# A change to a kernel

A Trainium2 kernel in raw Bass. Each change is traced through the code before it is run; then its result is given, and at the end why.

## The inputs

From the reference program:

~~~python
D_MODEL = 1024
BATCH = 1
SEQ = 512
DEPTH = 1
MIX_WIDTH = D_MODEL
CONV_WIDTH = MIX_WIDTH // 2
CONV_GROUPS = 8
CONV_K = 3
MLSTM_HEADS = 4
MLSTM_V_DIM = (MIX_WIDTH - CONV_WIDTH) // MLSTM_HEADS
MLSTM_QK_DIM = MLSTM_V_DIM // 2
CHUNK = 128
D_FF = 2816
FFN_RESIDUAL_SCALE = 0.5
EPS = 1e-6
NEG_INF = -1e30
IN_SIZES = (CONV_WIDTH, CONV_WIDTH, CONV_WIDTH,
            MLSTM_HEADS * MLSTM_QK_DIM, MLSTM_HEADS * MLSTM_QK_DIM,
            MLSTM_HEADS * MLSTM_V_DIM, MLSTM_HEADS * MLSTM_V_DIM,
            2 * MLSTM_HEADS, 2 * MLSTM_HEADS)
W_IN_COLS = sum(IN_SIZES)
N_HEADS = 16
HEAD_DIM = D_MODEL // N_HEADS
D_ATTN = N_HEADS * HEAD_DIM
BLOCK_Q = 128
SB_SCALE = HEAD_DIM ** -0.5
POOL_WINDOWS = (2, 4, 8, 16)
N_POOL_GROUPS = len(POOL_WINDOWS)
D_POOL = D_MODEL
POOL_GROUP_DIM = D_POOL // N_POOL_GROUPS
SPLITS = (D_ATTN, D_ATTN, D_ATTN, D_ATTN, D_POOL, D_POOL, D_MODEL, D_MODEL)
IN_COLS = sum(SPLITS)
_drawn_inputs = setup_inputs
def setup_inputs(seed=0):
    out = dict(first_inputs(seed))
    for name, value in second_inputs(seed + 1).items():
        if name != "x":
            out[name + "_2"] = value
    return out
def setup_inputs(seed=0):
    import zlib
    import numpy as np
    out = dict(_drawn_inputs(seed))
    spreads = {}
    factors = {'conv_b': 4.475,
     'gate_i_bias': 8.0,
     'mlstm_norm': 3.189,
     'norm_ffn2_post': 3.614,
     'norm_gain_2': 8.0,
     'b_ada_2': 8.0,
     'pool_scale_2': 8.0}
    for name, (base, spread) in spreads.items():
        noise = np.random.default_rng([zlib.crc32(name.encode()), seed]).standard_normal(out[name].shape)
        drawn = base * np.exp(spread * noise) if base else spread * noise
        out[name] = __import__('jax').numpy.asarray(drawn.astype(out[name].dtype))
    for name, factor in factors.items():
        out[name] = (out[name] * factor).astype(out[name].dtype)
    return out
~~~

## The kernel

This version passes the check below. Parts that the changes do not touch are left out, as marked.

~~~python
import concourse.bass as bass
from concourse import mybir
from contextlib import ExitStack
fp32 = mybir.dt.float32
f32r = mybir.dt.float32r
bf16 = mybir.dt.bfloat16
ALU = mybir.AluOpType
ACT = mybir.ActivationFunctionType
AX = mybir.AxisListType
P = 128
T = 512
TB = T // P
D = 1024
KD = D // P
FF = 2816
KF = FF // P
SLOT = 2048
CB = SLOT // KD
EPS = 1e-6
NEG = -1e30
ORDER = [7, 6, 5, 4, 0, 1, 2, 3]
PAIR = [6, 4, 0, 2]
COLS = slice(0, T // 2), slice(T // 2, T)
HEADS = 4
DK = 64
DV = 128
CONV = 512
QO, KO, VO, OO, GO = 3 * CONV, 3 * CONV + 256, 3 * CONV + 512, 3 * CONV + 1024, 3 * CONV + 1536
PAIRS = 8
WINDOWS = (2, 4, 8, 16)
ZSCALE = 0.125
NFI = 2 * FF // CB
NFO = KF // 2
S_F1I = 0
S_F1O = S_F1I + NFI
S_MIX = S_F1O + NFO
S_MO = S_MIX + 12
S_F2I = S_MO + 4
S_F2O = S_F2I + NFI
S_ATT = S_F2O + NFO
S_POOL = S_ATT + 2 * PAIRS
S_FIN = S_POOL + 9
S_OUT = S_FIN + 16
# ... lines 44 to 51 stand in the diff
                   4: [("mm", 0, 0, 1), ("S", 0, 1, 1), ("div", 0, 0, 1)], 5: [("S", 0, 1, 2), ("prep", 0, 1, 0)], 6: [("S", 0, 1, 3)],
                   7: [("prep", 0, 1, 1), ("weigh", 0, 1, 0)]}),
         (1, "qk", {0: [("weigh", 0, 1, 1)], 2: [("mm", 0, 1, 0), ("div", 0, 1, 0)], 4: [("mm", 0, 1, 1), ("div", 0, 1, 1)],
                    5: [("hn", 0, 0)], 6: [("hn", 0, 1)]}),
         (1, "v", {0: [("hx", 0, 0), ("hx", 0, 1)], 5: [("S", 1, 0, 0), ("S", 1, 0, 1)],
                   6: [("S", 1, 0, 2), ("hy", 0, 0), ("prep", 1, 0, 0)],
                   7: [("S", 1, 0, 3), ("hy", 0, 1), ("prep", 1, 0, 1)]}),
         (0, "hc", {0: [("weigh", 1, 0, 0), ("weigh", 1, 0, 1)], 1: [("hz", 0, 0), ("hz", 0, 1)], 2: [("vt", 1, 0), ("vt", 1, 1)],
                    4: [("mm", 1, 0, 0), ("S", 1, 1, 0), ("div", 1, 0, 0)], 5: [("S", 1, 1, 1)], 6: [("mm", 1, 0, 1), ("S", 1, 1, 2), ("div", 1, 0, 1)],
                    7: [("S", 1, 1, 3), ("prep", 1, 1, 0)]}),
         (0, "bg", {0: [("prep", 1, 1, 1), ("weigh", 1, 1, 0)], 1: [("weigh", 1, 1, 1)], 3: [("mm", 1, 1, 0), ("div", 1, 1, 0)],
                    4: [("conv", 0)], 6: [("mm", 1, 1, 1), ("div", 1, 1, 1), ("hn", 1, 0)], 7: [("hn", 1, 1)]}),
         (1, "o", {2: [("hx", 1, 0), ("hx", 1, 1)], 6: [("hy", 1, 0)], 7: [("hy", 1, 1)]}),
# ... lines 65 to 71 stand in the diff
        for step in during[k]:
            if step[0] in ("S", "cols", "vt", "hy"):
                WORK[step] = len(WORK) + 1
MIX_OUT = (0, 2, 3, 1)
MIX_READ = {entry[:2]: n + 1 for n, entry in enumerate(MIXER)}
ATT_PE = {0: [("Q", 0, 0), ("Q", 0, 1), ("PV", 1), ("V",)], 1: [("Q", 0, 2)], 2: [("Q", 0, 3)], 4: [("T", 0, 0), ("Q", 1, 0)],
          5: [("T", 0, 1)], 7: [("Q", 1, 1), ("T", 0, 2), ("Q", 1, 2)], 8: [("T", 0, 3)], 9: [("Q", 1, 3)],
          10: [("PV", 0), ("T", 1, 0)], 12: [("T", 1, 1)], 13: [("T", 1, 2)], 15: [("T", 1, 3)]}
ATT_ACT = {0: [("v2",), ("Q", 0, 0), ("sum", 1), ("Q", 0, 1), ("hi", 0, 0), ("V",)], 1: [("Q", 0, 2)], 2: [("Q", 0, 3), ("gah",)],
           4: [("T", 0, 0), ("hi", 0, 1), ("Q", 1, 0)], 5: [("T", 0, 1)], 7: [("T", 0, 2), ("sz",), ("Q", 1, 1)],
           8: [("T", 0, 3), ("Q", 1, 2)], 9: [("Q", 1, 3), ("k own",), ("hi", 1, 0)], 10: [("T", 1, 0), ("hi", 1, 1)],
           12: [("T", 1, 1), ("q own",), ("sum", 0)], 13: [("T", 1, 2), ("k other",)], 15: [("T", 1, 3)]}
ATT_DVE = {0: [("Q", 0, 0), ("sum", 1), ("gate",), ("Q", 0, 1), ("lo", 0, 0), ("V",)], 1: [("Q", 0, 2)],
           4: [("T", 0, 0), ("Q", 0, 3)], 5: [("T", 0, 1), ("lo", 0, 1), ("Q", 1, 0)], 7: [("T", 0, 2), ("zs",), ("Q", 1, 1)],
           8: [("T", 0, 3), ("Q", 1, 2)], 9: [("Q", 1, 3), ("gal",)], 10: [("T", 1, 0), ("lo", 1, 0)],
           12: [("T", 1, 1), ("k low",), ("sum", 0)], 13: [("T", 1, 2), ("q low",)], 15: [("T", 1, 3), ("lo", 1, 1)]}
ATT_LATE = ("PV", 1), ("sum", 1), ("gate",), ("gah",), ("gal",)
class Chain:
    def __init__(self, engine, sem):
        self.engine, self.sem, self.base, self.n, self.i, self.per = engine, sem, 0, 0, None, 0
    def enter(self, i, per, start=0):
        self.base, self.n, self.i, self.per = self.base + self.n - start * per, 0, i, per
    def leave(self, end):
        assert self.n == self.per, self.n
        self.base, self.n, self.i = self.base + end * self.per, 0, None
    def link(self, instruction):
        self.n += 1
        at = self.base + self.n
        if self.i is not None:
            at = self.i * self.per + at
        instruction.then_inc(self.sem, 1)
        self.engine.wait_ge(self.sem, at)
def program(nc, a, out):
    with ExitStack() as ctx:
        keep = ctx
        def sb(name, shape, dt=fp32, where=None):
            return (where or keep).enter_context(nc.sbuf_tensor(name, shape, dt))
        def sem(name):
            return ctx.enter_context(nc.semaphore(name))
        xT = sb("xT", [P, KD, T])
        ah = sb("ah", [P, KD, T], f32r)
        al = sb("al", [P, KD, T], f32r)
        raw = [sb(f"raw{i}", [P, SLOT]) for i in range(2)]
        wh = [sb(f"wh{i}", [P, SLOT], f32r) for i in range(2)]
        wl = [sb(f"wl{i}", [P, SLOT], f32r) for i in range(2)]
        sq = sb("sq", [P, 2, T])
        rstd = sb("rstd", [P, T])
        r4 = sb("r4", [P, TB])
        acc = sb("acc", [P, T])
        scrap = sb("scrap", [P, 4])
        tt = sb("tt", [P, 2, T])
        ident = sb("ident", [P, P])
        ones = sb("ones", [P, P])
        maskF = sb("maskF", [P, P])
        maskB = sb("maskB", [P, P])
        identb = sb("identb", [P, P], bf16)
        maskS = sb("maskS", [P, P], bf16)
        zero1 = sb("zero1", [P, 1])
        par_rows = sb("par_rows", [P, P])
        par = sb("par", [P, P])
        gbias = sb("gbias", [P, 1])
        gw = sb("gw", [P, KD, 16])
        sc = sb("sc", [P, KD])
        mod = sb("mod", [P, 24])
        gmod = sb("gmod", [P, KD])
        cT = sb("cT", [P, 2, TB, 64])
        d4 = sb("d4", [P, 2, TB // 2])
        h4 = sb("h4", [P, HEADS, TB])
        invc = sb("invc", [P, 4, 16])
        h7 = sb("h7", [P, T])
        room = sb("room", [P, 32])
        with ExitStack() as phase:
            hid = sb("hid", [P, KF, T], where=phase)
            sg = sb("sg", [P, 2, T], where=phase)
            gt = sb("gt", [P, 2, T], where=phase)
            rh = sb("rh", [P, 2, 2, T], f32r, where=phase)
            rl = sb("rl", [P, 2, 2, T], f32r, where=phase)
            ada_raw = sb("ada_raw", [P, KD, P], where=phase)
            ada = sb("ada", [P, 3 * D], where=phase)
        with ExitStack() as phase:
# ... lines 152 to 180 left out
                k2m = sb("k2m", [P, 2, T], f32r, where=inner)
# ... lines 182 to 237 left out
        sc_done, ada_in, ada_step, ada_mm, mod_done = sem("sc_done"), sem("ada_in"), sem("ada_step"), sem("ada_mm"), sem("mod_done")
# ... lines 239 to 244 left out
        pf_done, so_done = sem("pf_done"), sem("so_done")
# ... lines 246 to 265 left out
        for name, rows in vectors:
            col[name] = n_par
            n_par += rows
        def pcol(name, k):
            return par[:, col[name] + k:col[name] + k + 1]
        def load_vectors(engine, names, loaded):
            for name, rows in names:
                at = col[name]
                engine.dma_start(par_rows[at:at + rows, :], flat(a[name]).rearrange("(r p) -> r p", p=P)).then_inc(loaded, 16)
# ... lines 275 to 331 left out
        def _(sp):
# ... lines 333 to 367 left out
            for j, (p, kind, _) in enumerate(MIXER):
                n = S_MIX + j
# ... lines 370 to 372 left out
                else:
                    c0 = {"v": VO, "o": OO, "cg": CONV, "hc": 2 * CONV, "bg": 0}[kind] + CB * p
# ... lines 375 to 408 left out
        double = {S_MIX + j for j, s in enumerate(MIXER) if s[1] == "qk"} | set(range(S_ATT, S_POOL + 2))
# ... lines 410 to 413 left out
        def _(pool):
# ... lines 415 to 455 left out
            with pool.Fori(0, 3 * KD) as j:
# ... lines 457 to 463 left out
                nc.gpsimd.tensor_tensor(ada[:, bass.ds(j * P, P)], ada_raw[:, 0, :], ada_raw[:, 1, :],
# ... lines 465 to 471 left out
            pool.wait_ge(slot_used, S_MIX)
# ... lines 473 to 498 left out
        def _(act):
            chain = Chain(act, act_self)
            load_vectors(act, vectors[:9], par_in)
            def hi(n, i=0):
                step = landed[n] - landed[n - 2] if n >= 2 else 16
                act.wait_ge(raw_full[n % 2], i * step + landed[n])
                if n >= 2:
                    act.wait_ge(slot_used, i * 2 + (n - 1))
                nc.scalar.activation(wh[n % 2][:], raw[n % 2][:], ACT.Copy).then_inc(hi_done, 1)
# ... lines 508 to 541 left out
            def carry_over(stage, last, gain, x_stage, pre_gain):
# ... lines 543 to 573 left out
                read_out(1, 1)
                spread_copy(0)
                high(0, 0)
                squared(1, 2)
                read_out(1, 2)
                high(0, 1)
                squared(1, 3)
                read_out(1, 3)
                high(0, 2)
                high(0, 3)
                root(stage, 1)
                hi(last + 2)
                spread_copy(1)
                for q in range(4):
                    high(1, q)
            def post_norm(stage, o, last):
                load_root(o)
                def ready(j, k):
                    if k == 7:
                        act.wait_ge(h7_done, o + 1)
                    else:
                        act.wait_ge(*whole(o, last, j))
                squares(stage, ready, banks=True)
                root(stage)
            def ffn(f, stage, base_in, base_out):
                def unit(j, i=0):
                    act.wait_ge(hid_ready, i * 2 + (f * NFO + j + 1))
                    if j >= 2:
                        act.wait_ge(slot_used, i * 2 + (base_out + j - 1))
                    nc.scalar.activation(rh[:, j % 2, :, :], hid[:, bass.ds(i * 4 + 2 * j, 2), :], ACT.Copy).then_inc(rhi_done, 1)
                def pair(i, units=()):
                    hi(base_in + 2, i)
                    if isinstance(i, int) and i == 0:
                        root(stage)
                    for j in units:
                        unit(j)
                    act.wait_ge(gt_done, i + (f * NFO + 1))
                    nc.scalar.activation(sg[:], gt[:], ACT.Silu).then_inc(silu_done, 1)
                    hi(base_in + 3, i)
                pair(0)
                with act.Fori(1, NFO - 1) as i:
                    pair(i)
                pair(NFO - 1, (0, 1))
                with act.Fori(0, 4) as i:
                    for j in range(2):
                        hi(base_out + j + 2, i)
                        unit(j + 2, i)
                hi(base_out + 10)
                unit(10)
                hi(base_out + 11)
            act.wait_ge(const_done, 1)
            nc.scalar.activation(scrap[:, 0:1], zero1[:], ACT.Copy)
            for j, k in list(enumerate(ORDER))[X_DVE:]:
                act.wait_ge(xt_mm, j + 1)
                nc.scalar.activation(xT[:, k, :], ps[:, k, :], ACT.Copy).then_inc(x_act, 1)
            act.wait_ge(raw_first, 16)
            nc.scalar.activation(wh[0][:, FIRST], raw[0][:, FIRST], ACT.Copy).then_inc(hi_first, 1)
            act.wait_ge(par_ready, 1)
            act.wait_ge(x_act, KD - X_DVE)
            def other_half():
                act.wait_ge(raw_full[0], landed[0])
                nc.scalar.activation(wh[0][:, OTHER], raw[0][:, OTHER], ACT.Copy).then_inc(hi_done, 1)
            scaled_hi("norm_ffn1_pre", between=other_half)
            hi(1)
            squares(0, lambda j, k: None)
            nc.scalar.activation(sc[:], par[:, col["c_2"]:col["c_2"] + KD], ACT.Silu).then_inc(sc_done, 1)
            act.wait_ge(const_done, 1)
            load_root(3)
            ffn(0, 0, S_F1I, S_F1O)
            act.wait_ge(gpad, 1)
            act.wait_ge(gates_in, 16 * 5)
            for q in range(4):
                last = nc.scalar.activation(gh[:, :, 32 * q:32 * q + HEADS], gw[:, :, HEADS * q:HEADS * q + HEADS], ACT.Copy)
            last.then_inc(gw_hi, 1)
            carry_over(1, S_MIX - 1, "norm_ffn1_post", 1, "norm_mix_pre")
            squares(2, lambda j, k: None)
            def from_work(step, target, view=None):
                act.wait_ge(wk_mm, WORK[step])
                source = ps[:, 4 + WORK[step] % 2, :]
                nc.scalar.activation(target, source if view is None else view(source), ACT.Copy).then_inc(wk_free, 1)
# ... lines 654 to 659 stand in the diff
                    act.wait_ge(abs_done, 1)
                    chain.link(nc.scalar.activation(lrow, lrow, ACT.Exp))
                    nc.scalar.activation(lrow, lrow, ACT.Ln, bias=1.0).then_inc(ln_done, 1)
                elif kind == "rows" and step[0] == 2:
                    act.wait_ge(rows_done, 1)
                    nc.scalar.activation(erow[:], erow[:], ACT.Exp).then_inc(erow_done, 1)
                elif kind == "cols":
                    from_work(("cols",), cT[:], lambda s: s.rearrange("p (w b r) -> p w b r", b=TB, r=64))
                elif kind == "S":
                    act.wait_ge(p_ready, 4 * step[0] + 2 * step[1])
                    from_work((kind, *step), Sx[:, step[2], :])
                elif kind == "vt":
                    act.wait_ge(u_mm, 4 * step[0])
                    from_work((kind, *step), vS[:, step[1], :, 0:P], lambda s: s.rearrange("p (b d) -> p b d", d=P))
                elif kind == "prep":
                    p, h, d = step
                    u, row = 4 * p + 2 * h + d, 32 * d + 2 * p + h
                    if u >= 2:
                        act.wait_ge(u_mm, u - 1)
                    act.wait_ge(dg_done, u + 1)
                    act.wait_ge(wk_free, WORK[("cols",)])
                    for b in range(TB):
                        bias = cT[:, 0, b, row:row + 1]
                        t0, t1 = ((b + 1) * P, T) if d == 0 else (0, b * P)
                        if t1 > t0:
                            nc.scalar.activation(E[:, u % 2, b, t0:t1], Mb[:, 2 * h + d, t0:t1], ACT.Exp, bias=bias, scale=-1.0)
                        last = nc.scalar.activation(E[:, u % 2, b, b * P:(b + 1) * P], dg[:, b, :], ACT.Exp, bias=bias)
                    last.then_inc(E_done, 1)
                elif kind == "hn":
                    head = 2 * step[0] + step[1]
                    act.wait_ge(hr_done, head + 1)
                    nc.scalar.activation(h4[:, head, :], h4[:, head, :], ACT.Sqrt).then_inc(hsr_done, 1)
                elif kind == "hy":
                    from_work((kind, *step), tt[:, step[1], :])
                elif kind == "split":
                    unit = MIX_OUT[step[0]]
                    act.wait_ge(u_mm, 8)
                    act.wait_ge(*(evacuated[0, "bg"] if step[0] == 0 else (y_done, 2)))
                    nc.scalar.activation(yh[:, step[0], :, :], y_unit[unit], ACT.Copy).then_inc(rhi_done, 1)
            for n, (p, what, during) in enumerate(MIXER):
                b = 2 * (n % 2) if n else 6
                for k in range(KD):
                    if k == 3 and n and MIXER[n - 1][1] != "qk":
                        hi(S_MIX + n + 1)
# ... lines 704 to 710 stand in the diff
                        nc.scalar.activation(q2m[HALF[h], h, :], qS[HALF[h], :], ACT.Copy)
                    last = nc.scalar.activation(q2m[HALF[1], 0, :], qS[HALF[0], :], ACT.Copy)
                    last = nc.scalar.activation(q2m[HALF[0], 1, :], qS[HALF[1], :], ACT.Copy)
                    last.then_inc(qk_hi, 1)
                elif what == "o":
                    act.wait_ge(*evacuated[p, what])
                    nc.scalar.activation(sgo[:, 2 * p:2 * p + 2, :], sgo[:, 2 * p:2 * p + 2, :], ACT.Sigmoid).then_inc(so_done, 1)
            act.wait_ge(slot_used, S_MO)
            act.wait_ge(y_done, 4)
            nc.scalar.activation(ah[:, 0:2, :], y_unit[3], ACT.Copy).then_inc(rhi_done, 1)
            hi(S_MO + 1)
            act.wait_ge(*evacuated[1, "bg"])
            nc.scalar.activation(ah[:, 2:4, :], y_unit[1], ACT.Copy).then_inc(rhi_done, 1)
            hi(S_MO + 2)
            hi(S_MO + 3)
            hi(S_MO + 4)
            carry_over(3, S_F2I - 1, "norm_mix_post", 2, "norm_ffn2_pre")
            squares(4, lambda j, k: None)
            ffn(1, 4, S_F2I, S_F2O)
            post_norm(5, 2, S_ATT - 1)
            pre_norm(6, 3, 3, shift=True)
            hi(S_ATT + 1)
            act.wait_ge(att_init, 1)
            def att_step(step, r):
                kind, h = step[0], step[1] if len(step) > 1 else 0
                if kind == "Q":
                    i = step[2]
                    idx, n = 4 * h + i, (i + 1) * P
                    act.wait_ge(q_mm, r * 8 + (idx + 1))
                    act.wait_ge(w_done, r * 8 + max(idx - 1, 0))
                    nc.scalar.activation(g1[:, idx % 2, 0:n], ps[:, 4 + idx % 2, 0:n], ACT.Sigmoid, scale=-1.0)
                    nc.scalar.activation(be[:, idx % 2, 0:n], ps[:, 4 + idx % 2, 0:n], ACT.Sigmoid).then_inc(sig_done, 1)
                elif kind == "V":
                    act.wait_ge(v_mm, r + 1)
                    act.wait_ge(pv_mm, r * 2)
                    bank = ps[:, 6, :].rearrange("p (b d) -> p b d", d=P)
                    for e in range(2):
                        last = nc.scalar.activation(vph[:, e, :, HALF[e]], bank[:, :, HALF[e]], ACT.Copy)
                    last.then_inc(vhi_done, 1)
                    for e in range(2):
                        last = nc.scalar.activation(vp[:, e, :, HALF[e]], bank[:, :, HALF[e]], ACT.Copy)
                    last.then_inc(vp_done, 1)
                elif kind == "sum":
                    act.wait_ge(pv_mm, r * 2 + 1 if h == 0 else r * 2)
                    nc.scalar.activation(pvl[HALF[h], :], ps[HALF[1 - h], 7, :], ACT.Copy).then_inc(pv_low, 1)
                elif kind == "T":
                    i = step[2]
                    idx = 4 * h + i
                    act.wait_ge(t_mm, r * 8 + (idx + 1))
                    act.wait_ge(pv_mm, r * 2 + h)
                    nc.scalar.activation(wTh[:, 0:i + 1, i * P:(i + 1) * P],
                                         ps[:, 6, 0:(i + 1) * P].rearrange("p (b t) -> p b t", t=P), ACT.Copy).then_inc(thi_done, 1)
                elif kind == "gah":
                    act.wait_ge(ga_done, r)
                    nc.scalar.activation(gah[:, r - 1:r, :] if isinstance(r, int) else gah[:, bass.ds(act.snap(r - 1), 1), :],
                                         ga[:].unsqueeze(1), ACT.Copy).then_inc(gah_done, 1)
                elif kind == "hi":
                    if isinstance(r, int) and r == PAIRS - 1:
                        hi_half(S_POOL + h + 1, step[2])
                    else:
                        hi_half(S_ATT + h + 3, step[2], r)
                elif kind == "v2":
                    act.wait_ge(slot_used, r * 2 + (S_ATT + 2))
                    nc.scalar.activation(v2[:], ps[:, 2, :], ACT.Copy).then_inc(ve_done, 1)
                elif kind == "sz":
                    act.wait_ge(slot_used, r * 2 + (S_ATT + 2))
                    act.wait_ge(zs_done, r)
                    nc.scalar.activation(sz[:], ps[:, 3, :], ACT.Sigmoid).then_inc(sz_done, 1)
                elif kind == "k own":
                    read_k(r + 1)
                elif kind == "q own":
                    read_q(r + 1)
                elif kind == "k other":
                    read_k_other(r + 1)
            def hi_half(n, half, i=0):
                at = (OTHER, FIRST)[half]
                if half == 0:
                    act.wait_ge(raw_full[n % 2], i * (landed[n] - landed[n - 2]) + landed[n])
                    act.wait_ge(slot_used, i * 2 + (n - 1))
                nc.scalar.activation(wh[n % 2][:, at], raw[n % 2][:, at], ACT.Copy).then_inc(hi_done if half else hi_front, 1)
            def read_k(i):
# ... lines 792 to 818 left out
            hi(S_ATT + 2)
# ... lines 820 to 841 left out
            hi(S_POOL + 3)
# ... lines 843 to 848 left out
            for j in range(3, 8):
                hi(S_POOL + j + 1)
# ... lines 851 to 854 left out
            hi(S_FIN)
# ... lines 856 to 858 left out
            hi(S_FIN + 1)
# ... lines 860 to 885 left out
            for j in range(2):
                hi(S_OUT + j + 2)
# ... lines 888 to 898 left out
        def _(dve):
# ... lines 900 to 903 left out
            def variance(stage, bank, spread=True):
# ... lines 905 to 907 left out
                dve.wait_ge(*((rb_done if spread else rstd_done), NORM[stage] + 1))
# ... lines 909 to 935 left out
            def carry_over(stage, last, gain, x_stage, pre, pre_gain, early):
# ... lines 937 to 942 left out
                def normed(h, q):
# ... lines 944 to 949 left out
                    spread = ps[:, (7, 5)[h], COLS[0]] if q == 0 else rstd[:, COLS[h]]
                    target = by_pair(tt[:, q % 2, :])
                    if n == 4:
                        nc.vector.tensor_tensor(target[:, 0, :], gained_of(o, 1, 6), spread, ALU.mult)
                        nc.vector.scalar_tensor_tensor(target[:, 1, :], h7[:, COLS[0]], pcol(gain, 7), spread, ALU.mult, ALU.mult).then_inc(t_done, 1)
                    else:
                        nc.vector.tensor_tensor(target, gained_pair(o, h, q), spread.unsqueeze(1).to_broadcast([P, 2, T // 2]),
# ... lines 957 to 1089 left out
            carry_over(1, S_MIX - 1, "norm_ffn1_post", 1, 1, "norm_mix_pre", early=False)
            add_squares(2)
            def mixer_step(kind, *step):
                if kind == "ada":
                    dve.wait_ge(ada_mm, 1)
# ... lines 1095 to 1097 left out
                elif kind == "spread":
# ... lines 1099 to 1101 left out
                elif kind == "rows" and step[0] == 0:
# ... lines 1103 to 1106 left out
                elif kind == "rows" and step[0] == 1:
# ... lines 1108 to 1124 left out
                    dve.wait_ge(E_done, u)
                    mask = (maskF, maskB)[d]
                    nc.vector.scalar_tensor_tensor(dg, Mb[:, 2 * h + d, :].rearrange("p (b t) -> p b t", t=P), -1.0,
                                                   mask[:].unsqueeze(1).to_broadcast([P, TB, P]), ALU.mult, ALU.add).then_inc(dg_done, 1)
                elif kind == "weigh":
                    p, h, d = step
                    u = 4 * p + 2 * h + d
                    dve.wait_ge(E_done, u + 1)
                    dve.wait_ge(wk_free, WORK["S", p, h, TB - 1])
                    for b in range(TB):
                        t0, t1 = span(d, b)
                        last = nc.vector.tensor_tensor(E[:, u % 2, b, t0:t1], E[:, u % 2, b, t0:t1], Sx[:, b, t0:t1], ALU.mult)
                    last.then_inc(p_ready, 1)
                elif kind == "div":
                    p, h, d = step
                    u, row = 4 * p + 2 * h + d, 32 * d + 2 * p + h
                    dve.wait_ge(u_mm, u + 1)
                    blocks = ps[:, 6:8, 0:2 * (DV + 1)].rearrange("p w (b d) -> p w b d", d=DV + 1)
                    den, numer = blocks[:, :, :, DV], blocks[:, :, :, 0:DV]
                    each = d4[:].unsqueeze(3).to_broadcast([P, 2, 2, DV])
                    chain.link(nc.vector.tensor_tensor(d4[:], den, cT[:, 1, :, row].rearrange("p (w b) -> p w b", w=2), ALU.max))
                    chain.link(nc.vector.scalar_tensor_tensor(d4[:], den, -1.0, d4[:], ALU.mult, ALU.max))
                    chain.link(nc.vector.reciprocal(d4[:], d4[:]))
                    target = hs[:, h, :].rearrange("p (w b d) -> p w b d", w=2, d=DV)
                    if d == 0:
                        nc.vector.tensor_tensor(target, numer, each, ALU.mult).then_inc(h_done, 1)
                    else:
                        chain.link(nc.vector.tensor_tensor(dt_[:].rearrange("p (w b d) -> p w b d", w=2, d=DV), numer, each, ALU.mult))
                        nc.vector.tensor_tensor(hs[:, h, :], hs[:, h, :], dt_[:], ALU.add).then_inc(h_done, 1)
                    dve.wait_ge(h_done, u + 1)
                elif kind == "hn":
                    p, h = step
                    mean = h4[:, 2 * p + h, :]
                    chain.link(nc.vector.tensor_tensor(dt_[:], hs[:, h, :], hs[:, h, :], ALU.mult))
                    chain.link(nc.vector.tensor_reduce(mean, dt_[:].rearrange("p (b d) -> p b d", d=DV), AX.X, ALU.add))
                    chain.link(nc.vector.tensor_scalar(mean, mean, 1.0 / DV, EPS, ALU.mult, ALU.add))
                    nc.vector.reciprocal(mean, mean).then_inc(hr_done, 1)
                elif kind == "hx":
                    p, h = step
                    head = 2 * p + h
                    dve.wait_ge(hsr_done, head + 1)
                    target = hs[:, h, :].rearrange("p (b d) -> p b d", d=DV)
                    nc.vector.tensor_tensor(target, target, h4[:, head, :].unsqueeze(2).to_broadcast([P, TB, DV]), ALU.mult).then_inc(hn_done, 1)
                elif kind == "hz":
                    p, h = step
                    head = 2 * p + h
                    dve.wait_ge(wk_free, WORK["hy", p, h])
                    dve.wait_ge(so_done, p + 1)
                    nc.vector.scalar_tensor_tensor((yA, yB)[p][:, 2 + h, :], tt[:, h, :], pcol("mlstm_norm", head), sgo[:, head, :],
                                                   ALU.mult, ALU.mult).then_inc(y_done, 1)
                elif kind == "conv":
                    p = step[0]
                    dve.wait_ge(*evacuated[p, "hc"])
                    dve.wait_ge(wk_free, WORK["S", 1, 1, TB - 1])
                    for tap in (1, 0, 2):
                        for c in range(2):
                            w = pcol("conv_w", 4 * tap + 2 * p + c)
                            if tap == 1:
                                last = nc.vector.tensor_scalar(ct[:, c, :], ux[:, c, 1:T + 1], w, pcol("conv_b", 2 * p + c), ALU.mult, ALU.add)
                            else:
                                last = nc.vector.scalar_tensor_tensor(ct[:, c, :], ux[:, c, tap:tap + T], w, ct[:, c, :], ALU.mult, ALU.add)
                        chain.link(last)
                    chain.link(nc.vector.tensor_tensor(ct[:], ct[:], rstd[:].unsqueeze(1).to_broadcast([P, 2, T]), ALU.mult))
                elif kind == "split":
                    unit = MIX_OUT[step[0]]
                    dve.wait_ge(rhi_done, R_MO + step[0] + 1)
                    nc.vector.tensor_tensor(yl[:, step[0], :, :], y_unit[unit], yh[:, step[0], :, :].bitcast(fp32),
                                            ALU.subtract).then_inc(rlo_done, 1)
            for n, (p, what, during) in enumerate(MIXER):
                b = 2 * (n % 2) if n else 6
                for k in range(KD):
                    if k == 3 and n and MIXER[n - 1][1] != "qk":
                        lo(S_MIX + n + 1)
                    for step in during.get(k, ()):
                        mixer_step(*step)
                dve.wait_ge(slot_used, S_MIX + n + 1)
                sums, r2 = ps[:, b:b + 2, :], rstd[:].unsqueeze(1).to_broadcast([P, 2, T])
                if what == "qk":
                    if p:
                        dve.wait_ge(wk_free, WORK["S", 0, 1, TB - 1])
# ... lines 1205 to 1210 stand in the diff
                        own, other = HALF[h], HALF[1 - h]
                        nc.vector.tensor_tensor(k2m[other, h, :], kS[own, :], k2m[own, h, :].bitcast(fp32), ALU.subtract)
                        last = nc.vector.tensor_tensor(ql[own, h, :], qS[own, :], q2m[own, h, :].bitcast(fp32), ALU.subtract)
                    last.then_inc(qk_lo, 1)
                elif what == "v":
                    if p:
                        dve.wait_ge(wk_free, WORK["vt", 0, 1])
                    nc.vector.tensor_tensor(vT[:], sums, r2, ALU.mult).then_inc(pf_done, 1)
                elif what == "o":
                    nc.vector.tensor_tensor(sgo[:, 2 * p:2 * p + 2, :], sums, r2, ALU.mult).then_inc(pf_done, 1)
                elif what == "cg":
                    if p:
                        dve.wait_ge(*evacuated[0, "hc"])
                    nc.vector.tensor_tensor(cgS[:], sums, rsq.unsqueeze(1).to_broadcast([P, 2, T]), ALU.mult).then_inc(pf_done, 1)
                elif what == "hc":
                    dve.wait_ge(*evacuated[p, "cg"])
                    dve.wait_ge(edges, 1)
                    nc.vector.tensor_tensor(ux[:, :, 1:T + 1], cgS[:], sums, ALU.mult).then_inc(pf_done, 1)
                elif what == "bg":
                    nc.vector.tensor_tensor((yA, yB)[p][:, 0:2, :], ct[:], sums, ALU.mult).then_inc(pf_done, 1)
            for j in range(2):
                unit = MIX_OUT[2 + j]
                dve.wait_ge(rhi_done, R_MO + j + 3)
                nc.vector.tensor_tensor(al[:, 2 * j:2 * j + 2, :], y_unit[unit], ah[:, 2 * j:2 * j + 2, :].bitcast(fp32),
                                        ALU.subtract).then_inc(rlo_done, 1)
                lo(S_MO + j + 1)
            lo(S_MO + 3)
            lo(S_MO + 4)
            carry_over(3, S_F2I - 1, "norm_mix_post", 2, 2, "norm_ffn2_pre", early=True)
            add_squares(4)
            ffn(1, 4, S_F2I, S_F2O)
            post_norm(5, 2, S_ATT - 1, "norm_ffn2_post", 3)
            pre_norm(6, 3, lambda k: gmod[:, k:k + 1], shift=True)
            lo(S_ATT + 1)
            dve.wait_ge(att_init, 1)
            def att_step(step, r):
                kind, h = step[0], step[1] if len(step) > 1 else 0
                if kind == "Q":
                    i = step[2]
                    idx, n = 4 * h + i, (i + 1) * P
                    dve.wait_ge(sig_done, r * 8 + (idx + 1))
                    at = gc_at(i)
                    chain.link(nc.vector.tensor_tensor_scan(Gc[:, at:at + n][:, ::-1], g1[:, idx % 2, 0:n][:, ::-1],
                                                            zero1[:].to_broadcast([P, n]), 1.0, ALU.mult, ALU.add))
                    if not isinstance(r, int) or r * 8 + idx > 3:
                        dve.wait_ge(t_mm, r * 8 + (idx - 3))
                    nc.vector.tensor_tensor(wt_of(i), be[:, idx % 2, 0:n], Gc[:, at + 1:at + n + 1], ALU.mult).then_inc(w_done, 1)
                elif kind == "V":
                    dve.wait_ge(vhi_done, r + 1)
                    dve.wait_ge(vp_done, r + 1)
                    bank = ps[:, 6, :].rearrange("p (b d) -> p b d", d=P)
                    for e in range(2):
                        last = nc.vector.tensor_tensor(vp[:, e, :, HALF[1 - e]], bank[:, :, HALF[e]], vph[:, e, :, HALF[e]].bitcast(fp32), ALU.subtract)
                    last.then_inc(vlo_done, 1)
                elif kind == "sum":
                    dve.wait_ge(pv_low, r * 2 + 1 if h == 0 else r * 2)
                    if h == 0:
                        dve.wait_ge(gah_done, r)
                        dve.wait_ge(gal_done, r)
                    nc.vector.tensor_tensor(ga[HALF[h], :], ps[HALF[h], 7, :], pvl[HALF[h], :], ALU.add).then_inc(pv_sum, 1)
                elif kind == "T":
                    i = step[2]
                    idx = 4 * h + i
                    dve.wait_ge(thi_done, r * 8 + (idx + 1))
                    place = (slice(None), slice(0, i + 1), slice(i * P, (i + 1) * P))
                    nc.vector.tensor_tensor(wTl[place], ps[:, 6, 0:(i + 1) * P].rearrange("p (b t) -> p b t", t=P),
                                            wTh[place].bitcast(fp32), ALU.subtract).then_inc(tlo_done, 1)
                elif kind == "gate":
                    dve.wait_ge(pv_sum, r * 2)
                    dve.wait_ge(zs_done, r)
                    nc.vector.tensor_tensor(ga[:], ga[:], zs[:], ALU.mult).then_inc(ga_done, 1)
                elif kind == "gal":
                    one = slice(r - 1, r) if isinstance(r, int) else bass.ds(dve.snap(r - 1), 1)
                    dve.wait_ge(gah_done, r)
                    nc.vector.tensor_tensor(gal[:, one, :], ga[:].unsqueeze(1), gah[:, one, :].bitcast(fp32), ALU.subtract).then_inc(gal_done, 1)
                elif kind == "zs":
                    dve.wait_ge(sz_done, r + 1)
                    dve.wait_ge(ga_done, r)
                    nc.vector.tensor_tensor(zs[:], sz[:], ps[:, 3, :], ALU.mult).then_inc(zs_done, 1)
                elif kind == "lo":
# ... lines 1291 to 1440 left out
            variance(7, 7, spread=False)
# ... lines 1442 to 1447 left out
        def _(pe):
# ... lines 1449 to 1481 left out
            def last_slot(n, moving, ready, o, stage, before=None, whole_bank=None):
# ... lines 1483 to 1493 left out
                sums(stage, 7)
# ... lines 1495 to 1539 left out
            def sums(stage, bank):
# ... lines 1541 to 1550 left out
            def spread(stage, bank):
# ... lines 1552 to 1555 left out
            def ffn(f, pre, stage, base_in, base_out, o):
# ... lines 1557 to 1566 left out
                def norm(k):
                    if k == 4:
                        sums(stage, 4)
                    elif k == 6:
                        spread(stage, 4)
# ... lines 1572 to 1609 left out
                if f:
                    last_slot(base_out + 10, (rh[:, 0, :, :], rl[:, 0, :, :]), R_F2 + 11, o, stage + 1,
                              lambda: pe.wait_ge(h7_done, o + 1))
                    spread(stage + 1, 7)
# ... lines 1614 to 1630 left out
            def mixer_step(kind, *step):
                if kind == "ada":
                    pe.wait_ge(ada_step, 3 * KD)
                    for j in range(4 * step[0], 4 * step[0] + 4):
                        last = nc.tensor.matmul(ps[:, 0, j:j + 1], ada[:, j * P:(j + 1) * P], ones[:, 0:1], start=True, stop=True)
                    if step[0] == 5:
                        last.then_inc(ada_mm, 1)
                elif kind == "sums":
                    pe.wait_ge(rs_done, 2)
                    sums(2, 5)
                elif kind == "spread":
                    spread(2, 5)
# ... lines 1643 to 1650 left out
                elif kind == "S":
# ... lines 1652 to 1688 left out
            pe.wait_ge(lo_done, S_MIX + 1)
            pe.wait_ge(gw_lo, 1)
            for h in range(2):
                for j, k in enumerate(ORDER):
                    pe.wait_ge(a_ready, READY[1] + 8 * h + j + 1)
                    half_slot(S_MIX, h, j, 6)
# ... lines 1695 to 1701 left out
            for n, (p, what, during) in list(enumerate(MIXER))[1:]:
# ... lines 1703 to 1706 left out
                def steps(k):
                    for step in (during if n > 1 else V_STEPS).get(k, ()):
                        mixer_step(*step)
                in_slot(S_MIX + n, 0, 2 * (n % 2), (ah, al), steps=steps)
# ... lines 1711 to 1734 left out
            spread(6, 6)
# ... lines 1736 to 1868 left out
~~~

## The check

Each version is built for the chip and then run in the instruction-level simulator with its race detector on. The run must end, and the outputs must be finite and agree with the reference within bounds. A version can fail by a data race, a semaphore race, a deadlock, NaN or inf, wrong values, a read of memory that it has not written, or a refusal by the build. The simulator fills memory that was never written with NaN and refuses most reads of bytes that still belong to an earlier tile.

## Change 1, to the kernel above

~~~diff
--- before.py
+++ after.py
@@ -44,8 +44,8 @@
 S_END = S_OUT + 4
 POOL_ORDER = [("u", 0), ("u", 1), ("z", 0), ("u", 2), ("z", 1), ("u", 3), ("z", 2), ("z", 3)]
 MIXER = [(0, "qk", {6: [("spread",)], 7: [("rows", 0)]}),
-         (0, "v", {3: [("rows", 1)], 7: [("ada",)]}),
-         (0, "cg", {1: [("S", 0, 0, 0), ("S", 0, 0, 1)], 2: [("S", 0, 0, 2), ("S", 0, 0, 3), ("rows", 2)],
+         (0, "v", {}),
+         (0, "cg", {0: [("rows", 2)], 2: [("S", 0, 0, 0), ("S", 0, 0, 1)], 3: [("S", 0, 0, 2), ("S", 0, 0, 3)],
                     5: [("cols",)], 6: [("prep", 0, 0, 0)],
                     7: [("vt", 0, 0), ("vt", 0, 1), ("prep", 0, 0, 1), ("weigh", 0, 0, 0)]}),
          (0, "o", {0: [("weigh", 0, 0, 1)], 2: [("mm", 0, 0, 0), ("div", 0, 0, 0)], 3: [("S", 0, 1, 0)],
@@ -65,7 +65,7 @@
          (1, "cg", {0: [("hz", 1, 0)], 1: [("hz", 1, 1)], 2: [("split", 0)], 4: [("split", 1)]}),
          (1, "hc", {}),
          (1, "bg", {0: [("conv", 1)]})]
-V_STEPS = {0: [("ada", 0)], 1: [("ada", 1)], 2: [("ada", 2)], 3: [("ada", 3)], 4: [("sums",), ("ada", 4)], 5: [("ada", 5)], 6: [("spread",)]}
+V_STEPS = {0: [("ada", 0)], 1: [("ada", 1)], 2: [("ada", 2)], 3: [("sums",)], 4: [("ada", 3), ("spread",)], 5: [("ada", 4)], 6: [("ada", 5)]}
 WORK = {}
 for _, _, during in MIXER:
     for k in sorted(during):
@@ -654,6 +654,7 @@
             def mixer_step(kind, *step):
                 if kind == "spread":
                     root(2)
+                    hi(S_MIX + 2)
                 elif kind == "rows" and step[0] == 0:
                     act.wait_ge(zr_done, 1)
                     nc.scalar.activation(zrow, zrow, ACT.Identity, bias=gbias[:]).then_inc(z_done, 1)
@@ -704,7 +705,8 @@
                     for step in during.get(k, ()):
                         mixer_step(*step)
                 if what == "qk":
-                    hi(S_MIX + n + 2)
+                    if n:
+                        hi(S_MIX + n + 2)
                     act.wait_ge(*evacuated[p, what])
                     for h in range(2):
                         last = nc.scalar.activation(k2m[HALF[h], h, :], kS[HALF[h], :], ACT.Copy)
@@ -1205,6 +1207,9 @@
                     nc.vector.tensor_tensor(kS[:], ps[:, b + 1, :], rstd[:], ALU.mult)
                     nc.vector.scalar_tensor_tensor(qS[:], ps[:, b, :], ZSCALE, rstd[:], ALU.mult, ALU.mult).then_inc(pf_done, 1)
                     lo(S_MIX + n + 2)
+                    if n == 0:
+                        mixer_step("ada")
+                        mixer_step("rows", 1)
                     dve.wait_ge(qk_hi, p + 1)
                     dve.wait_ge(edges, 1)
                     for h in range(2):
~~~

### Trace

1. Hunks in order.
 - MIXER: entry 1 ("v") loses ("rows",1) at k=3 and ("ada",) at k=7. Entry 2 ("cg") gets ("rows",2) at k=0, and its four S steps move from k=1,2 to k=2,3.
 - V_STEPS (PE, slot S_MIX+1): sums(2,5) moves from k=4 to k=3 and spread(2,5) from k=6 to k=4. ada 3, 4, 5 go to k=4, 5, 6. Banks 0 and 5.
 - ACT "spread": after root(2) comes hi(S_MIX+2). It touches raw, wh and hi_done.
 - ACT "qk" tail: hi(S_MIX+n+2) runs only for n>0.
 - DVE "qk" tail, n=0: after lo(S_MIX+2), ada and rows 1 run before the wait on qk_hi.

2. Slot numbers. CB=2048/8=256, NFI=5632/256=22, KF=22 and NFO=11, so S_MIX=22+11=33. Slots 33 and 35 use wh[1], slot 34 uses wh[0]. Entry 0 has b=6 (banks 6,7), entry 1 has banks 2,3 and entry 2 has banks 0,1.

3. Is every hi issued once and in order? carry_over(1, 32, ...) issues hi(last+2)=hi(34). Then "spread" in entry 0 at k=6 issues hi(35). The qk tail skips at n=0. Entry 1 has a qk predecessor, so `MIXER[n - 1][1] != "qk"` blocks its k=3 call. Entry 2 at k=3 issues hi(36). For the second qk, n>0 keeps hi(S_MIX+n+2). "spread" stands once in MIXER, so hi(35) is issued once and hi_done keeps its count.

4. May hi(35) overwrite wh[1] there? hi(35) waits `slot_used >= n-1` = 34, which is slot 33 finished on PE. It also waits raw_full[1] for landed[35]. Neither wait is dropped by the move.

5. Can hi(35) block ACT in a cycle? It sits behind root(2), which needs sums(2,5), and PE issues sums inside slot 34 at k=3. By then slot 33 is issued and finishes without ACT. Slot 34 needs hi(34), already issued. The load of slot 35 needs raw[1] released by the work on slot 33, which lies before entry 0. The SP lines are left out, but that load order is not altered. No cycle appears.

6. DVE at entry 0: k=6 spread, k=7 rows 0, kS and qS with pf_done, lo(35), ada, rows 1, then `dve.wait_ge(qk_hi, p + 1)`. ACT at entry 0: root(2), hi(35), rows 0 (zr_done, z_done, abs_done, ln_done), evacuated, k2m/q2m, qk_hi. Does a circle arise if abs_done is raised only in DVE rows 1? DVE lo(35) needs the matching hi, and hi(35) now stands before ACT's rows 0. ada needs ada_mm from PE alone. So DVE reaches rows 1 whichever step raises abs_done. If rows 1 waits for ln_done, ACT reaches Ln before it waits for pf_done or gives qk_hi.

7. ada on DVE waits `ada_mm >= 1`. PE raises it at `step[0] == 5`, slot 34, k=6, after `pe.wait_ge(ada_step, 3 * KD)`, that is 24 Pool steps. Does PE need DVE between k=3 and k=6? sums needs rs_done 2, which ACT raises in spread_copy, and DVE's add_squares(2), both before entry 0. spread needs ACT's root(2) result, and root(2) waits for var_done from DVE's entry-0 spread, which needs the sums. Slot 34 needs lo(34), which the passing order put before DVE's own entry-0 spread, itself fed by PE inside slot 34. All are met before DVE stands at ada. Does ada's Pool loop need DVE progress beyond entry 0? Its lines are partly left out. PE asked for all 24 steps at k=0 of slot 34 before and still does, so that requirement precedes DVE's spread in both versions.

8. Are all six ada groups still issued? 0,1,2 at k=0,1,2, then 3 at k=4, 4 at k=5 and 5 at k=6: 24 columns of bank 0. Each matmul is start and stop in its own column. The Trainium skill's PSUM page says the start clears bits, not data, so interleaving sums and spread in bank 5 leaves earlier columns intact. PE completes matmuls in program order, so ada_mm on the last covers all.

9. Bank 0 against entry 2. PE overwrites bank 0 at slot 35, and DVE reads it in ada. That read moves earlier than its old place at entry 1, k=7. The guard on PE lies in lines 1695 to 1706, left out. lo(35) stood before ada in program order in the old version too, so it was not what protected the bank; the real guard is unseen and unaltered. A bank-0 read by DVE against slot 34 writes touches banks 2,3 on PE, so they do not collide.

10. Bank 5. PE sums then spread keep their order, with root(2) between them. The next writer is S(0,0,0): WORK=1, bank 4+1=5. Sorted k keeps S numbering at 1 to 4 and cols at 5, so bank parity and wk_free counts are unchanged. S uses k2m/q2m and their lows, which DVE finishes with qk_lo after its rstd spread read. The S wait lines on PE are left out; the move puts S later, not earlier.

11. rows 2 at entry 2, k=0. ACT waits `rows_done >= 1` before Exp on erow. DVE raises rows_done inside rows 1 in entry 0, earlier than before. Does that DVE step depend on ACT beyond rows 0? ACT between is k2m/q2m and nothing for "v". cols at k=5 still comes after rows 2. Removing ("ada",) and ("rows",1) from entry 1 drops nothing on ACT in the printed branches, as only rows 0 and rows 2 exist there.

12. Do the moved DVE steps race with ACT's k2m/q2m copies? ACT reads kS and qS and writes k2m and q2m, while DVE runs rows 1 on the row buffers. ACT's Exp/Ln on lrow precede these copies and DVE's kS write was already unordered with them, so lrow and kS must be apart. Lines 1108 to 1124 are left out; no printed line shows an overlap. k2m lows still wait qk_hi. The chain semaphore is counted at issue, so order changes renumber themselves. pf_done counts keep their order, as qS still raises it before ada.

13. Weighing. No printed count or wait breaks. The riskiest new access is hi(35) writing wh[1] earlier, closed by `act.wait_ge(slot_used, i * 2 + (n - 1))`. The riskiest wait, DVE lo(35) before ada and rows 1, is closed by hi(35) preceding ACT's rows 0. What remains is the unseen guard on bank 0 and the row buffers' placement. The forecast is a pass.

Verdict before the run: it passes the check (chance of passing: 83 in 100).

### Result

The version failed with a data race.

~~~text
RaceCondition: Single-core race (core 0)
WRITE(k2m) without proper synchronization with prior op READ(ada) which is PE instruction #1900, but this WRITE is only synchronized with PE instructions through #1893.
Prior Instruction I-4222 :  PE Matmult wait:S[ada_step]>=24 out=[dt.float32@ps_set+16:[[4096, 128], [1, 1]]] in=[dt.float32@ones_set:[[128, 128], [1, 1]], dt.float32@ada_set+2048:[[3072, 128], [1, 128]]] start_tensor_calc=True stop_tensor_calc=True tile_size=(128, 128) tile_position=(0, 0) 
[cut]
~~~

## Trying a fix

The message sets a WRITE of k2m against PE's READ of ada in instruction #1900; the write is ordered only after PE #1893. Column `ps_set+16` and `ada_set+2048` (16 * 128) give j=16, the first matmul of ("ada", 4). `k2m` and `ada` evidently share bytes across phases. ACT's `k2m` copies wait for `evacuated[0, "qk"]`, which DVE raises after its `rstd` spread read. Formerly PE issued ("spread",) at k=6, after every ada group. The new `V_STEPS` issues it at k=4, before groups 4 and 5, so that chain no longer covers them. ACT needs the end of group 5, `ada_mm`, before its first copy. Waiting there keeps the early spread and evacuation. DVE's own `k2m` write already follows its `ada_mm` wait.

~~~diff
--- before.py
+++ after.py
@@ -708,4 +708,6 @@
                     if n:
                         hi(S_MIX + n + 2)
+                    else:
+                        act.wait_ge(ada_mm, 1)
                     act.wait_ge(*evacuated[p, what])
                     for h in range(2):
~~~

ACT's copies now follow all 24 ada matmuls, because `ada_mm` rises on the last one and PE completes in order. No cycle arises: hi(34) and hi(35) precede the wait, and slot 34 needs nothing later from ACT. No count changes. The remaining risk is that `kS`, `qS` or the row buffers, written after the early spread but before this wait, also overlap the bytes of ada groups 4 and 5; their placement is left out. Chance of passing: 72 in 100.

The patched version passed the check.

The run confirms that one ACT wait orders the `k2m` copies after the ada reads; the patched version was not run on a chip. It cures the fault and keeps the early `spread`, giving up the overlap of the `k2m`/`q2m` copies with ada groups 4 and 5. What `evacuated[0, "qk"]` stands for is in left-out lines, so that link was likely, not read. Issuing both groups before `spread` in `V_STEPS` is another place to mend.

## Why change 1 failed

A wait on another engine's semaphore covers what that engine had completed at the increment, and what it had itself waited for by then; it covers nothing that was issued later. A write through a later tensor to memory that a closed `with ExitStack() as phase:` gave back must be ordered against the other engines' readers and writers of the same bytes, for example by a direct wait or by a chain of waits. Here the readers are PE's ada matmuls. Before the change the evacuation supplied this order, likely through `spread`, which PE then issued after all six groups.

The rule rests on the race detector's message, and the Trainium skill's architecture page calls unsynchronised access by independent engines a real hazard. A chip could therefore feed overwritten `ada` into the modulation sums. How often is not run.

The trace in hindsight. Step 8 is true as far as it goes, but stops short. It checked "Are all six ada groups still issued?" and the PSUM columns, but never asked who reuses the SBUF operand `ada` afterwards. Step 12 took up the `k2m`/`q2m` copies but weighed them only against `kS` and the row buffers, and step 13's "No printed count or wait breaks" leaves the same gap. Step 13 is false where it says that only the unseen guard on bank 0 and the row buffers' placement remain, and so is its forecast of a pass.

The print showed both halves: `ada` is allocated with `where=phase` in a stack that closes before `k2m` is allocated, and the old `V_STEPS` had `("ada", 5)` ahead of `("spread",)`. Step 10 noted only that sums and spread keep their order with each other, not that spread had overtaken `("ada", 4)` and `("ada", 5)`. Step 7 did find the `ada_mm` wait, but on DVE, where it does not hold back ACT's first copy; the patched version gives ACT one of its own.

To carry over. When a PE step whose result gates another engine is moved ahead of other PE steps, list what the overtaken steps read and write. Then check whether any later access to those bytes, also through a tensor of a later allocation phase, was ordered after them only through the moved step.
